# A change to a kernel

A Trainium2 kernel in raw Bass. Each change is traced through the code before it is run; then its result is given, and at the end why.

## The inputs

From the reference program:

~~~python
D_MODEL = 1024
BATCH = 1
SEQ = 256
DEPTH = 2
N_MIXERS = 2
N_A = (DEPTH + 1) // 2
N_B = DEPTH // 2
LRU_WIDTH = D_MODEL
N_LRU_BLOCKS = 4
LRU_BLOCK = LRU_WIDTH // N_LRU_BLOCKS
CONV_WIDTH = 4
LRU_C = 8.0
A_MIN = 0.9
A_MAX = 0.999
HEAD_DIM = 64
N_HEADS = D_MODEL // HEAD_DIM
Q_BLOCK = 128
D_FF = int(math.ceil(8 * D_MODEL / 3 / 256)) * 256
RMS_EPS = 1e-6
DEPTH_2 = 1
MOBA_HEADS = 8
MOBA_HEAD_DIM = 64
MOBA_WIDTH = MOBA_HEADS * MOBA_HEAD_DIM
MOBA_BLOCK = 256
MOBA_TOPK = 3
MOBA_QCHUNK = 128
HGRN_HEADS = 4
HGRN_KDIM = 128
HGRN_VDIM = 128
HGRN_WIDTH = HGRN_HEADS * HGRN_VDIM
HGRN_CHUNK = 64
LOG_DECAY_MASK = -1e4
EXP_CLIP = 30.0
REL_BUCKETS = 32
REL_MAX_DIST = 2048
PLE_DIM = 256
NEG_INF = -1e30
IN_COLS = (MOBA_WIDTH,) * 4 + (HGRN_HEADS * HGRN_KDIM,) * 2 + (HGRN_WIDTH,) * 2 + (D_MODEL,) * 2
IN_WIDTH = sum(IN_COLS)
_drawn_inputs = setup_inputs
def setup_inputs(seed=0):
    out = dict(first_inputs(seed))
    for name, value in second_inputs(seed + 1).items():
        if name != "x":
            out[name + "_2"] = value
    return out
def setup_inputs(seed=0):
    import zlib
    import numpy as np
    out = dict(_drawn_inputs(seed))
    spreads = {}
    factors = {'lru_gate_b': 8.0,
     'q_norm_gain_2': 8.0,
     'k_norm_gain_2': 8.0,
     'hgrn_out_gain_2': 4.085,
     'rel_bias_2': 5.824}
    for name, (base, spread) in spreads.items():
        noise = np.random.default_rng([zlib.crc32(name.encode()), seed]).standard_normal(out[name].shape)
        drawn = base * np.exp(spread * noise) if base else spread * noise
        out[name] = jnp.asarray(drawn.astype(out[name].dtype))
    for name, factor in factors.items():
        out[name] = (out[name] * factor).astype(out[name].dtype)
    return out
~~~

## The kernel

This version passes the check below. Parts that the changes do not touch are left out, as marked.

~~~python
from contextlib import ExitStack
import concourse.bass as bass
from concourse import mybir
F32 = mybir.dt.float32
F32R = mybir.dt.float32r
U32 = mybir.dt.uint32
ALU = mybir.AluOpType
ACT = mybir.ActivationFunctionType
P = 128
S = 256
D = 1024
DT = D // P
FF = 2816
# ... lines 14 to 22 stand in the diff
MASKED = -1e30
LRU_C = 8.0
EXP_CLIP = 30.0
FFN_PAIRS = FF // S
GROUPS = 4
HGRN_HEADS = 4
HEAD_ORDER = (1, 2, 3, 0)
LEVELS = (0, 64, 32, 16, 8, 4, 2, 1, 128)
STAGES = {}
_c = _b = 0
for _name, _n, _banks in (
    ("rec", 4, 1), ("gates_a", 1, 0), ("branch_a", 1, 1), ("gates_b", 1, 0),
    ("branch_b", 3, 1), ("lru_out", 4, 1),
    ("ffn_in0", 22, 1), ("ffn_out0", 11, 0), ("qkv", 12, 1), ("attn_out", 4, 1),
    ("ffn_in1", 22, 1), ("ffn_out1", 11, 0), ("mix_in", 24, 1), ("up_a", 2, 2), ("up_b", 2, 2),
    ("out2", 4, 1), ("ple", 1, 4), ("ple_gate", 4, 1),
):
    STAGES[_name] = (_c, _n, _b)
    _c += _n
    _b += _n * _banks
CHUNKS = _c
ROWS_A = (("mix_norm", 16), ("ffn_norm", 16), ("final_norm", 8), ("b_in", 16), ("conv_w", 32),
          ("conv_b", 8), ("gate_b", 16))
ROWS_B = (("lam", 8), ("norm_gain", 8), ("lb", 4), ("hgrn_gain", 4), ("q_gain", 1),
          ("k_gain", 1))
COL = {}
_r = 0
for _name, _n in ROWS_A + ROWS_B:
    COL[_name] = _r
    _r += _n
N_A = sum(n for _, n in ROWS_A)
N_B = sum(n for _, n in ROWS_B)
CONST = {}
_r = 0
for _name, _n in (("ident", 128), ("mean_d", 128), ("anti", 128), ("suffix", 128), ("neg", 128),
                  ("mean_head", 128), ("mean_v", 128), ("causal", 384), ("levels", 8 * 128),
                  ("bucket", 384)):
    CONST[_name] = _r
    _r += _n
N_CONST = _r
PIECES = [0] + [1] * (CHUNKS - 1)
for _layer in range(2):
    for _c in range(2 * FFN_PAIRS):
        PIECES[STAGES[f"ffn_in{_layer}"][0] + _c] = 2
OUT_ORDER = ((0, 0), (1, 0), (0, 1), (1, 1))
IN_ORDER = OUT_ORDER + tuple((q, r) for q in range(2, FFN_PAIRS) for r in range(2))
def unit_end(q):
    return 2 if q == 0 else 2 * q + 1
X_BANKS = (6, 7, 4, 5)
G_BANKS = (4, 5)
ACC_BANKS = ((6, 7), (4, 5))
def parts(c):
    return 4 if c == 0 else 2
def parts_done(c, n):
    return n if c == 0 else 2 * c + 2 + n
def landed(c):
    return 16 * sum(PIECES[c % RAWS:c + 1:RAWS])
MIX_ORDER = (0, 1, 2, 3, 4, 5, 10, 11, 8, 9, 12, 13, 6, 7, 14, 15, 16, 17, 18, 19, 20, 21, 22, 23)
def at(i, step, base):
    return base if i is None else i * step + base
def build(nc, t, out):
    ctx = ExitStack()
    with ctx:
# ... lines 86 to 89 left out
        raw = sb("raw", [P, RAWS, CHUNK])
        whi = sb("whi", [P, RING, CHUNK], F32R)
        wlo = sb("wlo", [P, RING, CHUNK], F32R)
# ... lines 93 to 189 left out
        raw_full = [[sem(f"raw_full{n}_{half}") for half in range(2)] for n in range(RAWS)]
        hi_done, lo_dve = map(sem, ("hi_done", "lo_dve"))
        chunk_done = sem("chunk_done")
# ... lines 193 to 240 left out
        def _(sp):
            def tiles(c, n):
                return raw[:, c % RAWS, :].rearrange("p (k n) -> p k n", n=n)
            def load(c, dst, src):
                half = dst.shape[1] // 2
                for part in range(2):
                    if c >= RAWS:
                        sp.wait_ge(lo_dve, parts_done(c - RAWS, (part + 1) * parts(c - RAWS) // 2))
                    rows = slice(part * half, (part + 1) * half)
                    sp.dma_start(dst[:, rows], src[:, rows]).then_inc(raw_full[c % RAWS][part], 16)
# ... lines 251 to 254 left out
            def gates(name, n):
                c = STAGES[name][0]
                for g in range(2):
                    sp.wait_ge(lo_dve, parts_done(c - RAWS, (g + 1) * parts(c - RAWS) // 2))
                    sp.dma_start(raw[:, c % RAWS, g * HALF:(g + 1) * HALF].rearrange("p (k n) -> p k n", n=S),
                                 w_gate[n][:, g]).then_inc(raw_full[c % RAWS][g], 16)
            def ffn(layer):
                c0 = STAGES[f"ffn_in{layer}"][0]
                for c in range(2 * FFN_PAIRS):
                    for part in range(2):
                        sp.wait_ge(lo_dve, parts_done(c0 + c - RAWS, part + 1))
                        rows = slice(2 * part, 2 * part + 2)
                        for u in range(2):
                            sp.dma_start(tiles(c0 + c, WIDE)[:, rows, u * S:(u + 1) * S],
                                         w_ffn_in[(layer, *IN_ORDER[c], u)][:, rows])\
                                .then_inc(raw_full[(c0 + c) % RAWS][part], 16)
# ... lines 271 to 275 left out
                for c in range(FFN_PAIRS):
                    for part in range(2):
                        n, k = divmod(4 * c + 2 * part, 2 * FFN_PAIRS)
                        sp.wait_ge(lo_dve, parts_done(c0 + c - RAWS, part + 1))
                        sp.dma_start(tiles(c0 + c, WIDE)[:, 2 * part:2 * part + 2], w_ffn_out[layer, n][:, k:k + 2])\
                            .then_inc(raw_full[(c0 + c) % RAWS][part], 16)
# ... lines 282 to 335 left out
        def _(pool):
            def output_bias():
                pool.wait_ge(sq_ready, 4)
                pool.wait_ge(chunk_done, STAGES["rec"][0] + 3 + 5)
# ... lines 340 to 344 left out
        def _(pe):
# ... lines 346 to 360 left out
            def columns_part(c, b, hi, lo, k0, k1, ready, count, k_tiles=DT, cols=S):
# ... lines 362 to 364 left out
                for k in range(k0, k1):
# ... lines 366 to 369 left out
                    for q in range(cols // S):
                        for m in range(2):
                            last = product(bank[(b + q) % 4][:, m * S:(m + 1) * S], c % RING,
                                           k * cols + q * S + m * P, hi[:, k, :], lo[:, k, :],
                                           k == 0 and m == 0, k == k_tiles - 1, True)
                if k1 == k_tiles:
                    last.then_inc(chunk_done, 1)
            def columns_first(c, b, hi, lo, ready, count, k_tiles=DT, cols=S):
                columns_part(c, b, hi, lo, 0, k_tiles, ready, count, k_tiles, cols)
            def columns(i, c, b, hi, lo, k_tiles=DT, cols=S, tok=False, between=None):
                part_ready(c, 1)
                for q in range(cols // S):
                    pe.wait_ge(banks_read, at(i, 4, b + q + 1))
                    dst = bank[(b + q) % 4]
                    for m in range(2):
                        for k in range(k_tiles):
# ... lines 386 to 391 left out
                            if tok:
                                last = product_tok(d, c % RING, k * cols, hi[:, k, m * P:(m + 1) * P],
                                                   lo[:, k, m * P:(m + 1) * P], **ends)
                            else:
                                last = product(d, c % RING, k * cols + q * S + m * P, hi[:, k, :],
                                               lo[:, k, :], **ends)
                last.then_inc(chunk_done, 1)
# ... lines 399 to 418 left out
            def outputs_wide(name, hi, lo, ready, xn, first=None, second=None):
                c0, _, b0 = STAGES[name]
                def part(c, k0, k1):
# ... lines 422 to 427 left out
                    for k in range(k0, k1):
# ... lines 429 to 433 left out
                        for a in range(2):
                            last = product_wide(bank[(b0 + 2 * n + a) % 4][:, :], (c0 + c) % RING, k,
                                                hi[:, kk, a * P:(a + 1) * P], lo[:, kk, a * P:(a + 1) * P],
                                                kk == 0, kk == DT - 1)
                    if k1 == 4:
                        last.then_inc(chunk_done, 1)
# ... lines 440 to 460 left out
            for j in range(4):
# ... lines 462 to 468 left out
                last.then_inc(chunk_done, 1)
# ... lines 470 to 489 left out
            def gates(name, n0):
                c = STAGES[name][0]
                chunk_ready(None, c)
                for q in range(4):
# ... lines 494 to 498 left out
                    for m in range(2):
                        for k in range(2):
                            last = product(bank[4 + q][:, m * S:(m + 1) * S], c % RING,
                                           (2 * q + k) * S + m * P, rchi[:, 2 * n + k, :],
                                           rclo[:, 2 * n + k, :], k == 0, k == 1)
                    last.then_inc(gate_mm if q < 3 else chunk_done, 1)
# ... lines 505 to 533 left out
            def ffn(layer, ready, count):
                c0, _, b0 = STAGES[f"ffn_in{layer}"]
                xn = 1 + 2 * layer
                for p, (q, r) in enumerate(IN_ORDER):
# ... lines 538 to 541 left out
                    for k in range(4):
# ... lines 543 to 547 left out
                        for a in range(2):
                            last = product_wide(bank[(b0 + 2 * q + a) % 4][:, :], (c0 + p) % RING, k,
                                                xhi[:, kk, a * P:(a + 1) * P], xlo[:, kk, a * P:(a + 1) * P],
                                                kk == 0, kk == DT - 1)
                    last.then_inc(chunk_done, 1)
# ... lines 553 to 559 left out
                for c in range(FFN_PAIRS):
                    part_ready(c0 + c, 1)
                    for i in range(4):
# ... lines 563 to 568 left out
                        for a in range(2):
                            cols = slice(k % 2 * S + a * P, k % 2 * S + (a + 1) * P)
                            last = product_wide(bank[ACC_BANKS[n][a]][:, :], (c0 + c) % RING, i,
# ... lines 572 to 575 left out
                    last.then_inc(chunk_done, 1)
# ... lines 577 to 751 left out
            for q in range(2):
                pe.wait_ge(banks_read, b0 + q + 1)
                for m in range(2):
                    for k in range(4):
                        last = product(bank[(b0 + q) % 4][:, m * S:(m + 1) * S], c0 % RING,
                                       k * 512 + q * S + m * P, yahi[:, k, :], yalo[:, k, :],
                                       k == 0, k == 3)
                if q == 0:
                    hgrn_squares()
            last.then_inc(chunk_done, 1)
            columns(None, c0 + 1, b0 + 2, yahi, yalo, k_tiles=4, cols=512)
            c0, _, b0 = STAGES["up_b"]
            columns_first(c0, b0, ybhi, yblo, yb_lo, 0, k_tiles=4, cols=512)
            columns(None, c0 + 1, b0 + 2, ybhi, yblo, k_tiles=4, cols=512)
            c0, _, b0 = STAGES["out2"]
            pe.wait_ge(yo_read, 1)
            outputs_wide("out2", mhi, mlo, m_lo, 5)
            c0p, _, b0p = STAGES["ple"]
            chunk_ready(None, c0p)
            for n in range(2):
                for a in range(2):
                    pe.wait_ge(banks_read, b0p + 2 * n + a + 1)
                    for k in range(2):
                        last = product_wide(bank[(b0p + 2 * n + a) % 4][:, :], c0p % RING, 2 * k + n,
                                            phi[:, k, a * P:(a + 1) * P], plo[:, k, a * P:(a + 1) * P],
                                            k == 0, k == 1)
            last.then_inc(chunk_done, 1)
            late_transposes(5, banks_read, b0 + 4 + 4)
            c0, _, b0 = STAGES["ple_gate"]
            def gate_part(c, a, k0, k1):
                n, r = divmod(c, 2)
                for k in range(k0, k1):
                    kk = 4 * r + k
                    if n == 0 and a == 0 and k % 2 == 0:
                        pe.wait_ge(x_lo, 20 + kk // 2 + 1)
                    last = product_wide(bank[(b0 + 2 * n + a) % 4][:, :], (c0 + c) % RING, k,
                                        xhi[:, kk, a * P:(a + 1) * P], xlo[:, kk, a * P:(a + 1) * P],
                                        kk == 0, kk == DT - 1)
                return last
            for c in range(4):
                chunk_ready(None, c0 + c)
                for a in range(2):
                    if c % 2 == 0:
                        pe.wait_ge(banks_read, b0 + c + a + 1)
                    last = gate_part(c, a, 0, 4)
                    if c % 2 and a == 0:
                        last.then_inc(pg_mm, 1)
                last.then_inc(chunk_done, 1)
        @block.scalar
        def _(act):
            own = [0]
            def link(ins):
                own[0] += 1
                ins.then_inc(act_own, 1)
                act.wait_ge(act_own, own[0])
            def split_part(c, n):
                width = CHUNK // parts(c)
                part = slice(n * width, (n + 1) * width)
                if c == 0:
                    act.wait_ge(w_first[n], 16)
                else:
                    act.wait_ge(raw_full[c % RAWS][n], landed(c))
# ... lines 814 to 820 stand in the diff
                if c + AHEAD < CHUNKS:
                    split(c + AHEAD)
            def pair(tensor, j):
                return tensor[:, 2 * j:2 * j + 2, :].rearrange("p a n -> p (a n)")
            def x_gain(xn, j, m):
                if xn == 4:
                    return two_gains[:, 2 * j + m:2 * j + m + 1]
                f = COL["mix_norm" if xn % 2 == 0 else "ffn_norm"] + xn // 2 * DT + 2 * j + m
                return par[:, f:f + 1]
            def norm_hi(xn, j):
                if xn == 0:
                    act.wait_ge(chunk_done, j + 1)
                else:
                    act.wait_ge(xt_mm, 4 * (xn - 1) + j + 1)
                src = bank[j if xn == 0 else X_BANKS[j]]
                if xn == 5:
                    nc.scalar.activation(pair(xhi, j), src[:, :], ACT.Copy).then_inc(x_hi, 1)
                    return
                for m in range(2):
                    ins = nc.scalar.activation(xhi[:, 2 * j + m, :], src[:, m * S:(m + 1) * S], ACT.Identity,
                                               scale=x_gain(xn, j, m))
                ins.then_inc(x_hi, 1)
            def norm_square(n, c, src=h, done=None):
                done = 4 * n + 2 * c if done is None else done
                for a in range(2):
                    k = 10 * n + 2 * c + a
                    if done:
                        act.wait_ge(sq_ready, done + a - 1)
                    nc.scalar.activation(sq[:, a * WIDE:(a + 1) * WIDE], src[:, a, c * WIDE:(c + 1) * WIDE], ACT.Square,
                                         accum_out=stat[:, k:k + 1]).then_inc(sq_ready, 1)
            def norm_squares_two(c):
                norm_square(4, c, h, 16 + 4 * c)
                act.wait_ge(hg_ready, 2 * c + 2)
                norm_square(5, c, hg, 18 + 4 * c)
            def norm_root(n):
                act.wait_ge(ms_ready, n + 1)
                nc.scalar.activation(stat[:, 10 * n + 6:10 * n + 8], stat[:, 10 * n + 4:10 * n + 6], ACT.Sqrt,
                                     scale=1.0 / D, bias=eps).then_inc(sd_ready, 1)
            act.dma_start(const[:, 0:256], t["consts"][:, 0:256]).then_inc(s_ident, 16)
            act.dma_start(prow[0:16, 0, :], t["mix_norm"].rearrange("l (t p) -> (l t) p", p=P))\
                .then_inc(s_gain, 16)
            nc.scalar.preload_act_table_set("sqrt_and_others")
            act.wait_ge(s_x[0], 16)
            norm_square(0, 0)
            act.wait_ge(s_x[1], 16)
            nc.scalar.activation(rs[:, :], h[:, 1, WIDE:], ACT.Square,
                                 accum_out=stat[:, 3:4]).then_inc(sq_ready, 1)
            act.wait_ge(ms_ready, 1)
            act.wait_ge(sq_ready, 3)
            nc.scalar.activation(stat[:, 7:8], stat[:, 3:4], ACT.Sqrt, scale=1.0 / D, bias=stat[:, 5:6])
            act.wait_ge(sq_dve, 1)
            act.sem_inc(sq_ready, 1)
            nc.scalar.activation(stat[:, 6:7], stat[:, 2:3], ACT.Sqrt, scale=1.0 / D, bias=stat[:, 4:5])\
                .then_inc(sd_ready, 1)
            split_part(0, 0)
            act.wait_ge(gain_done, 1)
            for j in range(4):
                norm_hi(0, j)
                if j < 3:
# ... lines 880 to 889 left out
            def last_tap(j):
                act.wait_ge(chunk_done, STAGES["rec"][0] + j + 5)
# ... lines 892 to 901 left out
            def gate_sigmoids(name, n0):
                for q in range(4):
                    if q < 3:
                        act.wait_ge(gate_mm, 3 * (n0 // 2) + q + 1)
                    else:
                        act.wait_ge(chunk_done, STAGES[name][0] + 5)
# ... lines 908 to 926 left out
                                         scale=hc8[:, f:f + 1]).then_inc(a_ready, 1)
            def gate_root(n0):
                act.wait_ge(a_ready, 4 * n0 + 8)
                for n in (n0, n0 + 1):
                    nc.scalar.activation(rg[:, n, :], rg[:, n, :], ACT.Sqrt).then_inc(mult_ready, 1)
            def branch_gelu(c, j):
                act.wait_ge(chunk_done, c + 5)
                for m in range(2):
                    cols = slice(m * S, (m + 1) * S)
                    f = COL["b_in"] + 2 * j + m
                    ins = nc.scalar.activation(gel[:, j, cols], bank[j][:, cols], ACT.Gelu_apprx_tanh,
                                               bias=par[:, f:f + 1])
                ins.then_inc(banks_read, 1)
            def y_hi_of(n):
                act.wait_ge(y_ready, n + 1)
                nc.scalar.activation(pair(yhi, n), rc[:, n, :], ACT.Copy).then_inc(y_hi, 1)
            last_tap(0)
            split(3)
            rec_hi(0)
            last_tap(1)
            split(4)
            rec_hi(1)
            last_tap(2)
            split(5)
            rec_hi(2)
            last_tap(3)
            act.wait_ge(bkt_done, 1)
            act.dma_start(bias_dram, bucket_bias[:, :]).then_inc(bkt_out, 16)
            split(6)
            nc.scalar.preload_act_table_set("sigmoid_and_others")
            gate_sigmoids("gates_a", 0)
            nc.scalar.preload_act_table_set("exp_and_others")
            rec_hi(3)
            split(7)
            gate_decay(0)
            gate_root(0)
            split(8)
            nc.scalar.preload_act_table_set("sigmoid_and_others")
            gate_sigmoids("gates_b", 2)
            split(9)
            gate_decay(2)
            nc.scalar.preload_act_table_set("gelu_apprx_tanh_and_others")
            branch_gelu(STAGES["branch_a"][0], 0)
            c0 = STAGES["branch_b"][0]
            branch_gelu(c0, 1)
            act.wait_ge(bkt_out, 16)
            y_hi_of(0)
            y_hi_of(1)
            gate_root(2)
            act.wait_ge(hi_done, parts_done(10, 2))
            split(11)
            nc.scalar.preload_act_table_set("gelu_apprx_tanh_and_others")
            branch_gelu(c0 + 1, 2)
            branch_gelu(c0 + 2, 3)
            split(12)
            y_hi_of(2)
            y_hi_of(3)
            act.wait_ge(p_t, 1)
            nc.scalar.activation(phi[:, :, :].rearrange("p a n -> p (a n)"), bank[5][:, :],
# ... lines 986 to 992 stand in the diff
                norm_square(xn, 0)
                act.wait_ge(banks_read, b0 + 4 + 4)
# ... lines 995 to 1001 stand in the diff
            split_part(c0 + 2 + AHEAD, 1)
            norm_wide(1, c0, b0)
            def ffn(layer):
                xn = 1 + 2 * layer
                c0, _, b0 = STAGES[f"ffn_in{layer}"]
                def sigmoids(q):
                    act.wait_ge(chunk_done, c0 + unit_end(q) + 5)
                    if q == 0:
                        act.wait_ge(rt_ready, xn + 1)
                    if q >= 2:
                        act.wait_ge(banks_read, b0 + 2 * (q - 2) + 1 + 5)
                    for a in range(2):
                        nc.scalar.activation(sg[:, q % 2, a, :], bank[(b0 + 2 * q + a) % 4][:, 0:S], ACT.Sigmoid,
                                             scale=stat[:, 10 * xn + 8 + a:10 * xn + 9 + a]).then_inc(sig_ready, 1)
                def gate_hi(q):
                    act.wait_ge(gt_mm, FFN_PAIRS * layer + q + 1)
                    nc.scalar.activation(ghi[:, q, :], bank[G_BANKS[q % 2]][:, :], ACT.Copy).then_inc(g_hi, 1)
                for p in range(2 * FFN_PAIRS):
                    if p == 1:
                        norm_root(xn)
                    if p == 3:
                        sigmoids(0)
                    if p > 3 and p % 2 == 0:
                        sigmoids(p // 2 - 1)
                    split(c0 + p + AHEAD)
                    if p == 5:
                        gate_hi(0)
                    if p > 5 and p % 2 == 0:
                        gate_hi(p // 2 - 2)
                c0o = STAGES[f"ffn_out{layer}"][0]
                for c in range(FFN_PAIRS):
                    if c == 0:
                        sigmoids(FFN_PAIRS - 1)
                    split(c0o + c + AHEAD)
                    if c == 0:
                        gate_hi(FFN_PAIRS - 2)
                        nc.scalar.preload_act_table_set("sqrt_and_others")
                    if c == 2:
                        gate_hi(FFN_PAIRS - 1)
                    if c == 7:
                        norm_hi(xn + 1, 0)
                        norm_hi(xn + 1, 1)
                        if layer:
                            norm_squares_two(0)
                        else:
                            norm_square(2, 0)
                act.wait_ge(acc_read, 4 * layer + 4)
                if layer:
                    norm_squares_two(1)
                    norm_hi(xn + 1, 2)
                    norm_hi(xn + 1, 3)
                    act.wait_ge(ms_ready, 5)
                    two = stat[:, 40:60].rearrange("p (n x) -> p n x", x=10)
                    nc.scalar.activation(two[:, :, 6:8], two[:, :, 4:6], ACT.Sqrt, scale=1.0 / D)\
                        .then_inc(sd_ready, 1)
                else:
                    norm_square(2, 1)
                    norm_root(2)
# ... lines 1060 to 1085 left out
            for g in range(GROUPS):
                for q in range(3):
                    ahead(c0 + 3 * g + q)
# ... lines 1089 to 1097 left out
            ahead(STAGES["attn_out"][0])
            log_terms(GROUPS - 1)
            fail_hi(GROUPS - 1)
            ahead(STAGES["attn_out"][0] + 1)
# ... lines 1102 to 1109 left out
            ahead(c0 + 2)
# ... lines 1111 to 1165 left out
            for c in range(24):
                if c == 9:
                    moba_copies(0)
                ahead(c0 + c)
# ... lines 1170 to 1210 left out
            ahead(STAGES["up_a"][0])
# ... lines 1212 to 1222 left out
            ahead(STAGES["up_a"][0] + 1)
            for c in range(2):
                ahead(STAGES["up_b"][0] + c)
# ... lines 1226 to 1228 left out
            for c in range(3):
                ahead(c0 + c)
            norm_hi(5, 0)
            norm_hi(5, 1)
            ahead(c0 + 3)
            ahead(STAGES["ple"][0])
# ... lines 1235 to 1237 left out
            for n in range(2):
                for c in (2 * n, 2 * n + 1):
                    ahead(c0 + c)
                for a in range(2):
                    if a == 0:
                        act.wait_ge(pg_mm, n + 1)
                    else:
                        act.wait_ge(chunk_done, c0 + 2 * n + 1 + 5)
# ... lines 1246 to 1250 left out
        def _(dve):
# ... lines 1252 to 1258 left out
            def split_part(c, n):
# ... lines 1260 to 1262 left out
                nc.vector.tensor_tensor(wlo[:, c % RING, part], raw[:, c % RAWS, part],
                                        whi[:, c % RING, part].bitcast(F32), ALU.subtract).then_inc(lo_dve, 1)
# ... lines 1265 to 1267 left out
            def ahead(c):
                if c + AHEAD < CHUNKS:
                    split(c + AHEAD)
# ... lines 1271 to 1317 left out
            def residual_wide(name, n):
                c0, _, b0 = STAGES[name]
                dve.wait_ge(chunk_done, c0 + 2 + n + 5)
                for a in range(2):
                    residual(n, a, bank[(b0 + 2 * n + a) % 4], banks_read)
            def norm_end(name, xn):
                residual_wide(name, 1)
                ahead(STAGES[name][0] + 3)
# ... lines 1326 to 1328 left out
            def evacuate(i, c, b, dst, op=None):
                dve.wait_ge(chunk_done, c + 5)
# ... lines 1331 to 1357 left out
            nc.vector.memset(small[32:33, 84:92], MASKED).then_inc(relb_pad, 1)
            b_rec = par[:, COL["b_in"] + DT:COL["b_in"] + 2 * DT]
            taps = [par[:, COL["conv_w"] + n * DT:COL["conv_w"] + (n + 1) * DT] for n in range(4)]
            link(nc.vector.tensor_tensor(conv_bias, taps[0], taps[1], ALU.add))
            for n, weights in ((2, taps[0]), (1, conv_bias)):
                nc.vector.scalar_tensor_tensor(out=edge[:, n, :], in0=weights, scalar=-1.0, in1=b_rec,
                                               op0=ALU.mult, op1=ALU.mult)
            link(nc.vector.tensor_tensor(sp_b, conv_bias, taps[2], ALU.add))
            nc.vector.scalar_tensor_tensor(out=edge[:, 0, :], in0=sp_b, scalar=-1.0, in1=b_rec,
                                           op0=ALU.mult, op1=ALU.mult)
            link(nc.vector.tensor_tensor(conv_bias, sp_b, taps[3], ALU.add))
            link(nc.vector.tensor_tensor(conv_bias, conv_bias, b_rec, ALU.mult))
            link(nc.vector.tensor_tensor(conv_bias, conv_bias, par[:, COL["conv_b"]:COL["conv_b"] + DT],
                                         ALU.add))
            nc.vector.tensor_scalar(q_gain, col("q_gain"), 0.125, None, ALU.mult).then_inc(par_done, 1)
            split(1)
            split(2)
            def lru_constants():
                lam = par[:, COL["lam"]:COL["lam"] + 8]
                dve.wait_ge(sp_abs, 1)
                link(nc.vector.tensor_scalar(sp_b, lam, -1.0, 0.0, ALU.mult, ALU.max))
                link(nc.vector.tensor_tensor(sp_b, sp_b, sp_a, ALU.add))
                nc.vector.tensor_scalar(hc8, sp_b, 0.5 * LRU_C, None, ALU.mult)
                link(nc.vector.tensor_scalar(nc8, sp_b, -LRU_C, None, ALU.mult))
                link(nc.vector.reciprocal(lb_a, lb_b))
                link(nc.vector.tensor_tensor(lb_a, lb_a, lb_b, ALU.mult))
                link(nc.vector.tensor_tensor(lbv, lb_a, lb_a, ALU.subtract))
                nc.vector.tensor_scalar(omlb, lbv, -1.0, 1.0, ALU.mult, ALU.add).then_inc(lru_const, 1)
            def convolve(j):
                dve.wait_ge(chunk_done, STAGES["rec"][0] + j + 5)
                dve.wait_ge(tap_ready, j + 1)
                first = rc[:, j, :].rearrange("p (m n) -> p m n", m=2)[:, :, 0:3]
                before = [mark(nc.vector.tensor_tensor(
                    first, first, edge[:, :, 2 * j:2 * j + 2].rearrange("p t f -> p f t"), ALU.add))] * 2
                for tap in (2, 1, 0):
                    marks = []
                    for m in range(2):
                        f = 2 * j + m
                        late = 3 - tap
                        dst = rc[:, j, m * S + late:(m + 1) * S]
                        dve.wait_ge(dve_own, before[m])
                        ins = nc.vector.scalar_tensor_tensor(
                            out=dst, in0=bank[j][:, m * S:(m + 1) * S - late], scalar=col("conv_w", tap * DT + f),
                            in1=dst, op0=ALU.mult, op1=ALU.add)
                        if tap == 0 and m == 1:
                            ins.then_inc(banks_read, 1)
                        else:
                            marks.append(mark(ins))
                    before = marks
                dve.wait_ge(dve_own, marks[0])
            def conv_lo(j):
                dve.wait_ge(rc_hi, j + 1)
                nc.vector.tensor_tensor(pair(rclo, j), rc[:, j, :], pair(rchi, j).bitcast(F32),
                                        ALU.subtract).then_inc(rc_lo, 1)
            def gated_input(n):
                dve.wait_ge(gate_read, 4 * (n // 2) + 3 + n % 2)
                link(nc.vector.tensor_tensor(ig[:, n, :], ig[:, n, :], rc[:, n, :], ALU.mult))
            def decay_factor(n):
                dve.wait_ge(a_ready, 8 * (n // 2) + 2 * (n % 2) + 2)
# ... lines 1417 to 1423 stand in the diff
                    nc.vector.tensor_copy(whi[:, c % RING, part], raw[:, c % RAWS, part]).then_inc(hi_done, 1)
                    split_part(c, n)
            def scan(n):
                dve.wait_ge(mult_ready, n + 1)
                link(nc.vector.tensor_tensor(rg[:, n, :], rg[:, n, :], ig[:, n, :], ALU.mult))
                for m in range(2):
                    cols = slice(m * S, (m + 1) * S)
                    ins = nc.vector.tensor_tensor_scan(ig[:, n, cols], av[:, n, cols], rg[:, n, cols],
                                                       0.0, ALU.mult, ALU.add)
                link(ins)
            def output(n):
                dve.wait_ge(banks_read, STAGES["branch_a"][2] + n + 5)
                nc.vector.tensor_tensor(rc[:, n, :], gel[:, n, :], ig[:, n, :], ALU.mult).then_inc(y_ready, 1)
            def output_lo(n):
                dve.wait_ge(y_hi, n + 1)
                nc.vector.tensor_tensor(pair(ylo, n), rc[:, n, :], pair(yhi, n).bitcast(F32),
                                        ALU.subtract).then_inc(y_lo, 1)
            convolve(0)
            split(3)
            conv_lo(0)
            lru_constants()
            dve.wait_ge(bkt_t, 1)
            nc.vector.tensor_copy(bucket_bias[:, :], bank[7][0:8, 0:384]).then_inc(bkt_done, 1)
            convolve(1)
            split(4)
            conv_lo(1)
            convolve(2)
            split(5)
            conv_lo(2)
            convolve(3)
            split(6)
            conv_lo(3)
            split(7)
            gated_input(0)
            gated_input(1)
            decay_factor(0)
            decay_factor(1)
            scan(0)
            split(8)
            scan(1)
            gated_input(2)
            gated_input(3)
            split(9)
            split_alone(10)
            decay_factor(2)
            decay_factor(3)
            output(0)
            output(1)
            output_lo(0)
            output_lo(1)
            scan(2)
            split_part(11, 0)
            scan(3)
            split_part(11, 1)
            output(2)
            output(3)
            split_part(12, 0)
            output_lo(2)
            output_lo(3)
            split_part(12, 1)
            split(13)
            dve.wait_ge(p_hi, 1)
# ... lines 1486 to 1492 stand in the diff
            norm_lo(1, 0)
            norm_lo(1, 1)
            split_part(c0 + 2 + AHEAD, 1)
            norm_end("lru_out", 1)
            def ffn(layer):
                xn = 1 + 2 * layer
                c0, _, b0 = STAGES[f"ffn_in{layer}"]
                def gated(q):
                    marks = []
                    for a in range(2):
                        dve.wait_ge(sig_ready, 2 * (FFN_PAIRS * layer + q) + a + 1)
                        if q >= 2:
                            dve.wait_ge(gt_mm, FFN_PAIRS * layer + q - 1)
                        marks.append(mark(nc.vector.scalar_tensor_tensor(
                            out=gt[:, q % 2, a, :], in0=bank[(b0 + 2 * q + a) % 4][:, 0:S], scalar=tok(xn, a),
                            in1=sg[:, q % 2, a, :], op0=ALU.mult, op1=ALU.mult)))
                    for a in range(2):
                        dve.wait_ge(dve_own, marks[a])
                        nc.vector.scalar_tensor_tensor(
                            out=gt[:, q % 2, a, :], in0=bank[(b0 + 2 * q + a) % 4][:, S:], scalar=tok(xn, a),
                            in1=gt[:, q % 2, a, :], op0=ALU.mult, op1=ALU.mult).then_inc(banks_read, 1)
                def final_gain(c):
                    cols = slice(c * WIDE, (c + 1) * WIDE)
                    for a in range(2):
                        dve.wait_ge(acc_read, 4 * layer + 2 * c + a + 1)
                        nc.vector.tensor_tensor(hg[:, a, cols], h[:, a, cols], fgain[:, cols], ALU.mult)\
                            .then_inc(hg_ready, 1)
                def norm_sum_two():
                    dve.wait_ge(sq_ready, 24)
                    two = stat[:, 40:60].rearrange("p (n x) -> p n x", x=10)
                    link(nc.vector.tensor_tensor(two[:, :, 4:6], two[:, :, 0:2], two[:, :, 2:4], ALU.add))
                    link(nc.vector.tensor_scalar(stat[:, 44:46], stat[:, 44:46], D * EPS, None, ALU.add))
                    nc.vector.scalar_tensor_tensor(out=stat[:, 54:56], in0=stat[:, 44:46], scalar=EPS,
                                                   in1=stat[:, 54:56], op0=ALU.mult, op1=ALU.add)\
                        .then_inc(ms_ready, 1)
                    norm_lo(4, 2)
                    norm_lo(4, 3)
                    dve.wait_ge(sd_ready, 5)
                    nc.vector.reciprocal(two[:, :, 8:10], two[:, :, 6:8]).then_inc(rt_ready, 1)
                    dve.wait_ge(rt_ready, 5)
                    factor_diagonal(5)
                def gate_lo(q):
                    dve.wait_ge(g_hi, FFN_PAIRS * layer + q + 1)
                    nc.vector.tensor_tensor(glo[:, q, :], bank[G_BANKS[q % 2]][:, :], ghi[:, q, :].bitcast(F32),
                                            ALU.subtract).then_inc(g_lo, 1)
                for p in range(2 * FFN_PAIRS):
                    if p == 1:
                        norm_factor(xn)
                        if layer:
                            link(nc.vector.tensor_tensor(two_gains, gains("final_norm"), gains("norm_gain"),
                                                         ALU.mult))
                    if p == 3:
                        gated(0)
                    if p > 3 and p % 2 == 0:
                        gated(p // 2 - 1)
                    split(c0 + p + AHEAD)
                    if p == 5:
                        gate_lo(0)
                    if p > 5 and p % 2 == 0:
# ... lines 1552 to 1555 left out
                for c in range(FFN_PAIRS):
                    if c == 0:
                        gated(FFN_PAIRS - 1)
                    split(c0o + c + AHEAD)
# ... lines 1560 to 1572 left out
                dve.wait_ge(chunk_done, c0o + 10 + 5)
# ... lines 1574 to 1616 left out
            for g in range(GROUPS):
                for q in range(3):
# ... lines 1619 to 1625 left out
                    ahead(c)
# ... lines 1627 to 1630 left out
                    if q == 0:
                        dve.wait_ge(chunk_done, c + 5)
# ... lines 1633 to 1637 left out
                    if q == 2:
                        dve.wait_ge(chunk_done, c + 5)
# ... lines 1640 to 1645 left out
            ahead(c0a)
            neg_log_fail(GROUPS - 1)
            ahead(c0a + 1)
            exponents(GROUPS - 1)
            outputs(GROUPS - 1)
            split_part(c0a + 2 + AHEAD, 0)
            residual_wide("attn_out", 0)
            split_part(c0a + 2 + AHEAD, 1)
# ... lines 1654 to 1665 left out
            def token_values(c, dst, c_cols):
                dve.wait_ge(chunk_done, c0 + c + 5)
# ... lines 1668 to 1772 left out
            for c in range(24):
# ... lines 1774 to 1779 left out
                ahead(c0 + c)
# ... lines 1781 to 1857 left out
                ins = nc.vector.scalar_tensor_tensor(
                    out=ke[:, cols], in0=bank[4 + n // 2][:, n % 2 * S:(n % 2 + 1) * S],
                    scalar=col("hgrn_gain", n), in1=whole(bg)[:, cols], op0=ALU.mult, op1=ALU.mult)
            ins.then_inc(yo_read, 1)
            dve.wait_ge(yo_read, 1)
            ahead(STAGES["up_a"][0])
            for n in range(2):
                cols = slice(n * PAIR, (n + 1) * PAIR)
                dve.wait_ge(yo_sd, n + 1)
                nc.vector.tensor_tensor(ke[:, cols], ke[:, cols], qe[:, cols], ALU.mult).then_inc(yb_ready, 1)
            for n in range(2):
                cols = slice(n * PAIR, (n + 1) * PAIR)
                dve.wait_ge(yb_ready, n + 1)
                dve.wait_ge(yb_hi, n + 1)
                nc.vector.tensor_tensor(pair(yblo, n), ke[:, cols], pair(ybhi, n).bitcast(F32),
                                        ALU.subtract).then_inc(yb_lo, 1)
            c0, _, b0 = STAGES["up_a"]
            for c in range(2):
                if c:
                    ahead(c0 + c)
                dve.wait_ge(chunk_done, c0 + c + 5)
                for n in (2 * c, 2 * c + 1):
                    dve.wait_ge(gate_sig, 4 + n + 1)
                    nc.vector.tensor_tensor(ga[:, n, :], bank[(b0 + n) % 4][:, :], ga[:, n, :], ALU.mult)\
                        .then_inc(banks_read, 1)
            c0, _, b0 = STAGES["up_b"]
            for c in range(2):
                ahead(c0 + c)
                dve.wait_ge(chunk_done, c0 + c + 5)
                for n in (2 * c, 2 * c + 1):
                    dve.wait_ge(gate_sig, 10 + n + 1)
                    nc.vector.tensor_tensor(gb[:, n, :], bank[(b0 + n) % 4][:, :], gb[:, n, :], ALU.mult)\
                        .then_inc(banks_read, 1)
                    read(b0 + n)
                    nc.vector.tensor_tensor(ga[:, n, :], ga[:, n, :], gb[:, n, :], ALU.add)\
                        .then_inc(m_ready, 1)
                for n in (2 * c, 2 * c + 1):
                    dve.wait_ge(m_ready, n + 1)
                    dve.wait_ge(m_hi, n + 1)
                    nc.vector.tensor_tensor(pair(mlo, n), ga[:, n, :], pair(mhi, n).bitcast(F32),
                                            ALU.subtract).then_inc(m_lo, 1)
            c0, _, b0 = STAGES["out2"]
            ahead(c0)
            ahead(c0 + 1)
            ahead(c0 + 2)
            residual_wide("out2", 0)
            norm_lo(5, 0)
            norm_lo(5, 1)
            residual_wide("out2", 1)
            ahead(c0 + 3)
            c0, _, b0 = STAGES["ple"]
            dve.wait_ge(chunk_done, c0 + 5)
            for n in range(2):
                for a in range(2):
                    nc.vector.tensor_copy(ple[:, a, n * WIDE:(n + 1) * WIDE], bank[(b0 + 2 * n + a) % 4][:, :])\
                        .then_inc(banks_read, 1)
            ahead(c0)
            norm_lo(5, 2)
# ... lines 1916 to 1921 stand in the diff
                for a in range(2):
                    dve.wait_ge(pg_sig, 2 * n + a + 1)
                    link(nc.vector.tensor_tensor(xg[:, a, :], xg[:, a, :], ple[:, a, cols], ALU.mult))
                    nc.vector.tensor_tensor(h[:, a, cols], h[:, a, cols], xg[:, a, :], ALU.add)\
                        .then_inc(fin_ready, 1)
def constants():
    import numpy as np
    c = np.zeros((P, N_CONST), np.float32)
    def put(name, value, off=0):
        value = np.asarray(value, np.float32)
        c[:value.shape[0], CONST[name] + off:CONST[name] + off + value.shape[1]] = value
    k, q = np.arange(P)[:, None], np.arange(P)[None, :]
    put("ident", k == q)
    put("anti", k + q == P - 1)
    put("suffix", -1.0 * (k >= q))
    put("neg", -np.ones((P, P)))
    put("mean_d", np.full((P, P), 1.0 / D))
    put("mean_head", (k // 64 == q // 64) / 64.0)
    put("mean_v", np.full((P, P), 1.0 / P))
    for off in (0, S):
        put("causal", np.where(k < q, 0.0, MASKED), off)
    put("levels", k == q)
    for n, m in enumerate(LEVELS[1:-1]):
        late = np.arange(P)[np.arange(P) // m % 2 == 1][None, :]
        put("levels", (k // (2 * m) == late // (2 * m)) & (k // m % 2 == 0), (n + 1) * P)
    dist = 255 - np.arange(384)
    far = 16 + (np.log(np.maximum(dist, 16) / 16.0) / np.log(2048 / 16.0) * 16).astype(np.int64)
    bucket = np.where(dist < 0, 32, np.where(dist < 16, dist, np.minimum(far, 31)))
    put("bucket", np.arange(33)[:, None] == bucket[None, :])
    return c
_INS = ["x", "mix_norm", "ffn_norm", "final_norm", "lru_w_in", "lru_b_in", "lru_conv_w", "lru_conv_b",
        "lru_gate_w", "lru_gate_b", "lru_lambda", "lru_w_out", "lru_b_out", "attn_w_qkv", "attn_w_o",
        "ffn_w_in", "ffn_w_out", "p_2", "norm_gain_2", "w_in_2", "q_norm_gain_2", "k_norm_gain_2",
        "rel_bias_2", "hgrn_lb_logits_2", "hgrn_out_gain_2", "w_up_a_2", "w_up_b_2", "w_out_2",
        "w_ple_2", "w_ple_gate_2"]
def kernel(**inputs):
    import numpy as _np
    import concourse.bacc as _bacc
    from concourse import mybir as _mybir
    from concourse.bass_utils import run_bass_kernel_spmd as _run
    nc = _bacc.Bacc("TRN2", target_bir_lowering=False, num_devices=1)
    arrays, aps = {}, {}
    given = {name: _np.ascontiguousarray(inputs[name]) for name in _INS}
    given["consts"] = constants()
    for name, a in given.items():
        arrays[f"in_{name}"] = a
        aps[name] = nc.dram_tensor(f"in_{name}", a.shape, _mybir.dt.from_np(a.dtype),
                                   kind="ExternalInput").ap()
    out = nc.dram_tensor("out_0", (1, S, D), _mybir.dt.float32, kind="ExternalOutput").ap()
    build(nc, aps, out)
    r = _run(nc, [arrays], core_ids=[0])
    return r.results[0]["out_0"]
~~~

## The check

Each version is built for the chip and then run in the instruction-level simulator with its race detector on. The run must end, and the outputs must be finite and agree with the reference within bounds. A version can fail by a data race, a semaphore race, a deadlock, NaN or inf, wrong values, a read of memory that it has not written, or a refusal by the build. The simulator fills memory that was never written with NaN and refuses most reads of bytes that still belong to an earlier tile.

## Change 1, to the kernel above

~~~diff
--- before.py
+++ after.py
@@ -14,9 +14,9 @@
 PAIR = 2 * S
 CHUNK = 2048
 HALF = CHUNK // 2
-RAWS = 2
-RING = 4
-AHEAD = 3
+RAWS = 4
+RING = 3
+AHEAD = 2
 WIDE = 512
 NORMS = 6
 EPS = 1e-6
@@ -814,7 +814,7 @@
                 nc.scalar.activation(whi[:, c % RING, part], raw[:, c % RAWS, part], ACT.Copy).then_inc(hi_done, 1)
             def split(c):
                 if c >= RING:
-                    act.wait_ge(chunk_done, c + 1)
+                    act.wait_ge(chunk_done, c - RING + 5)
                 for n in range(parts(c)):
                     split_part(c, n)
             def ahead(c):
@@ -986,7 +986,6 @@
                                  ACT.Copy).then_inc(p_hi, 1)
             split(13)
             c0, _, b0 = STAGES["lru_out"]
-            ahead(c0 + 1)
             def norm_wide(xn, c0, b0):
                 ahead(c0 + 3)
                 act.wait_ge(banks_read, b0 + 2 + 4)
@@ -995,7 +994,7 @@
                 norm_square(xn, 1)
                 norm_hi(xn, 2)
                 norm_hi(xn, 3)
-            act.wait_ge(chunk_done, c0 + 2 + AHEAD + 1)
+            act.wait_ge(chunk_done, c0 + 2 + AHEAD - RING + 5)
             split_part(c0 + 2 + AHEAD, 0)
             norm_hi(1, 0)
             norm_hi(1, 1)
@@ -1417,7 +1416,7 @@
                 link(nc.vector.scalar_tensor_tensor(out=ig[:, n, :], in0=av[:, n, :], scalar=1.0, in1=ig[:, n, :],
                                                     op0=ALU.add, op1=ALU.mult))
             def split_alone(c):
-                dve.wait_ge(chunk_done, c + 1)
+                dve.wait_ge(chunk_done, c - RING + 5)
                 for n in range(2):
                     part = slice(n * HALF, (n + 1) * HALF)
                     dve.wait_ge(raw_full[c % RAWS][n], landed(c))
@@ -1486,7 +1485,6 @@
             nc.vector.tensor_tensor(whole(plo), bank[5][:, :], whole(phi).bitcast(F32),
                                     ALU.subtract).then_inc(p_lo, 1)
             c0 = STAGES["lru_out"][0]
-            ahead(c0 + 1)
             dve.wait_ge(bout_in, 32)
             residual_wide("lru_out", 0)
             split_part(c0 + 2 + AHEAD, 0)
@@ -1916,6 +1914,7 @@
             norm_lo(5, 3)
             c0, _, b0 = STAGES["ple_gate"]
             ahead(c0)
+            ahead(c0 + 1)
             read(STAGES["ple"][2] + 3)
             for n in range(2):
                 cols = slice(n * WIDE, (n + 1) * WIDE)
~~~

### Trace

1. Hunks in order.
- Constants: `RAWS` 2→4, `RING` 4→3, `AHEAD` 3→2; these size `raw`, `whi`, `wlo` and `raw_full`, and feed every `c % RAWS` and `c % RING`.
- ACT `split`: the `chunk_done` wait goes from `c + 1` to `c - RING + 5`.
- ACT lru_out: `ahead(c0 + 1)` is removed.
- ACT: the wait before `split_part(c0 + 2 + AHEAD, 0)` is reworded.
- DVE `split_alone`: same formula change.
- DVE lru_out: `ahead(c0 + 1)` is removed.
- DVE ple_gate: `ahead(c0 + 1)` is added.

2. Space. One slot is 2048 fp32, or 8 KiB per partition. Before: 2 + 4 + 4 = 10 slots, 80 KiB. After: 4 + 3 + 3 = 10 slots, 80 KiB. The total does not move. `raw_full` grows from 4 to 8 semaphores. The Trainium skill gives 256 per core, and the named ones printed are far fewer, though the whole list is left out.

3. Is the new wait the right one for slot reuse? `chunk_done` starts with four increments for the first transposes (`act.wait_ge(chunk_done, j + 1)` in `norm_hi(0, j)`), so chunk k is done at k + 5, as `last_tap` has it. Chunk c overwrites the slot of c − RING, which is done at c − RING + 5. With RING 4 that was c + 1; now it is c + 2. Chunk 3 waits for 5 (chunk 0), chunk 13 for 15 (chunk 10). DVE writes `wlo` only after ACT's `hi_done` for that part (the waiting lines, 1260 to 1262, are left out), so it inherits the order. `split_alone(10)` waits for 12, chunk 7; 10 % 3 = 7 % 3 = 1. The reuse is covered.

4. Raw side. `load(c)` waits for `lo_dve` of chunk c − 4, the previous user of slot c % 4. `gates` has no guard, but its first chunk is 4: `parts_done(0, 2)` = 2 and `parts_done(0, 4)` = 4, the two halves of the four-part chunk 0. `landed(4)` = 16·(0 + 1) = 16; `landed(14)` sums chunks 2, 6, 10, 14 = 1+1+1+2, giving 80. Each slot refill waits for its last reader, so one `raw_full` semaphore never mixes two chunks. In-flight pieces on one semaphore are awaited only at their full total, which is the condition the Trainium skill's DMA page sets.

5. Could the stricter early waits make a cycle? ACT has split 1 and 2 before `last_tap(0)` (its calls lie in left-out lines; DVE's are printed). `split(3)` to `split(6)` wait for chunks 0 to 3, each after the `last_tap` for that chunk. `split(7)` wants chunk 4, already awaited in `gate_sigmoids("gates_a", 0)`. `split(9)` wants chunk 6, awaited by the gates_b sigmoids. `split(12)` wants chunk 9, awaited by `branch_gelu(c0 + 2, 3)`.

6. The waits that are really new: `split(8)` for chunk 5, `split_alone(10)` for 7, `split(11)` for 8. Chunk 5 uses a weight already split, bank 0, and `banks_read` 5 from `convolve(0)`. Chunk 7 uses bank 1 and `convolve(1)`; chunk 8 uses bank 2 and `convolve(2)`. All convolutions precede `split(6)` on DVE. None of the three needs `y` or chunk 10. DVE stuck in `split_alone(10)` withholds `output(0)`, which ACT awaits only in `y_hi_of(0)`, after `branch_gelu(c0, 1)` has itself awaited chunk 7. No cycle appears in the printed lines.

7. lru_out, c0 = 10. `split(13)` now waits for 15, the value the removed `ahead(11)` = `split(14)` had waited for at the same place (14 + 1). Then `split_part(14)` waits for 10+2+2−3+5 = 16; formerly 10+2+3+1 = 16. `norm_wide` does `ahead(13)` = chunk 15, waiting for 17; formerly chunk 16 with 17. The FFN starts at `split(14 + 0 + 2)` = 16. The sequence 13, 14, 15, 16 has neither gap nor repeat. DVE follows it: `split(13)`, parts of 14, `norm_end` with 15, then 16. `residual_wide` waits for chunks 12 and 13, both split earlier.

8. AHEAD − RING stays at −1, so every `ahead(c)` site before the tail keeps its `chunk_done` threshold and merely prepares one chunk fewer. Does anything then await a chunk that is not yet split? FFN, p = 3: `sigmoids(0)` awaits chunk 2 with 4 split. p = 4: chunk 3, with 5 split. p = 20: `sigmoids(9)` awaits chunk 19, with 21 split. `gate_hi(0)` at p = 5 needs a transpose on PE with chunks up to 7 split; `gate_hi(10)` at c = 2 has output chunks up to 4, and its data is first used in output chunk 5. PE's transpose positions are left out. At output c = 7, `norm_hi` comes with chunk 9 split, while the first half's last product is in chunk 5. The final wait for chunk 10 follows all splits.

9. Later stages. out2: `ahead` for c0 to c0+2 leaves out2's chunk 3 and ple split before `residual_wide` asks for them. up_a and up_b await chunk c with c + 1 at least ready. The waits inside qkv and mix_in stand partly in left-out lines.

10. The tail. Chunk ple_gate 3 used to come from `ahead(c0)`; now it comes from `ahead(c0 + 1)`. ACT's loop for n = 0 already calls `ahead(c0)` and `ahead(c0 + 1)` before `pg_mm`. DVE's added call matches, before `pg_sig`. It requires ple_gate chunk 0 done, which needs `norm_lo(5, 0)` and `norm_lo(5, 1)` plus ple's bank reads, all earlier on DVE. `ahead(c0 + 2)` and `ahead(c0 + 3)` exceed CHUNKS and do nothing. Without the DVE call PE would starve; with it every chunk gets both halves.

11. Weighing. No slot is overwritten early, counts agree, and space is unchanged. The riskiest new access is DVE's write of chunk 10 into the slot of chunk 7, closed by `dve.wait_ge(chunk_done, c - RING + 5)`. What remains is a possible starvation in the unseen PE order with one chunk less of lookahead. The forecast is that the version passes.

Verdict before the run: it passes the check (chance of passing: 86 in 100).

### Result

The version passed the check. It also gave the right result on a Trainium2 chip.

## Why change 1 passed

A near version deadlocked:

~~~text
DeadlockException: Deadlock detected!
simulate(): machine quiescent with 44 timeline(s) still parked — deadlock:
  core 0 I-6529: parked on SemWait { wait: SyncWait { sync_type: semaphore, id: 117, ant_name: Some("lo_dve"), wait_mode: sem_ge_imm, wait_value: Some(268), wait_reg: None }, receive_overhead_ns: 29 }
  core 0 I-6546: parked on DeviceA
~~~

From that version to this one:

~~~diff
--- before.py
+++ after.py
@@ -1915,4 +1915,5 @@
             c0, _, b0 = STAGES["ple_gate"]
             ahead(c0)
+            ahead(c0 + 1)
             read(STAGES["ple"][2] + 3)
             for n in range(2):
~~~

With `AHEAD` cut from 3 to 2, every `ahead(c)` reaches one chunk less far, so the easiest break is the last chunk, whose split could vanish. Summing `STAGES` gives `CHUNKS` = 133 and `ple_gate` as chunks 129 to 132. On the vector queue `ahead(c0)` now reaches 129 + 2 = 131; in the starting kernel it reached 129 + 3 = 132 and needed no further call. The added `ahead(c0 + 1)` runs `split(132)` before the wait on `pg_sig`.

The scalar loop already calls `ahead(c0)` and `ahead(c0 + 1)` at n = 0, so only the vector half was missing.

The near version differs by that one line. It parks on `lo_dve` at 268, which is `parts_done(132, 2)` = 264 + 2 + 2: both halves of chunk 132 written to `wlo`. The parked instruction is likely the tensor queue's `chunk_ready(None, c0 + c)` at c = 3; the message names no engine and that body is left out. The rule comes from the code: each chunk needs both its `whi` and its `wlo` parts written (by both engines, or by the vector queue alone as in `split_alone(10)`), or the last chunk's consumer waits for a count that no instruction makes.

Slot reuse also holds: `chunk_done` is c + 5 after chunk c, so `c - RING + 5` waits for the slot's previous chunk.

The trace in hindsight. The forecast was right. Step 10 decided it: it moved the last chunk from `ahead(c0)` to `ahead(c0 + 1)` and said "Without the DVE call PE would starve", which the near run bears out, though which engine parked is only likely.

One slip in step 10: "`ahead(c0 + 2)` and `ahead(c0 + 3)` exceed CHUNKS". The first gives 133, equal to `CHUNKS`; the test `c + AHEAD < CHUNKS` still makes both do nothing. Step 9 also has `residual_wide` asking for ple; it waits only for out2's chunks 2 and 3, and ple's chunk is awaited later by `dve.wait_ge(chunk_done, c0 + 5)`. The other counts recompute.

Step 11 ranked the `split_alone` write above the tail, where the near version broke.

Steps 3, 5, 8 and 9 leaned on left-out lines: the vector wait on `hi_done`, the scalar splits of 1 and 2, the transposes, the qkv and mix_in waits. The pass settles the starvation doubt for this program.

To carry over. When a lookahead distance is shortened, count on each engine's queue which call now prepares the last chunk, and compare the final semaphore total with the value its consumer awaits.
